# A change to a kernel

A Trainium2 kernel in Tile. Each change is traced through the code before it is run; then its result is given, and at the end why.

## The inputs

From the reference program:

~~~python
D_MODEL = 1024
BATCH = 1
SEQ = 256
DEPTH = 1
GRID_W = 64
CTX_LEN = 256
N_HEADS = 8
HEAD_DIM = 64
ATT_W = N_HEADS * HEAD_DIM
WIN_H = 8
WIN_W = 16
POOL_WINDOWS = (2, 4, 8, 16)
POOL_GROUPS = 4
POOL_DIM = 128
POOL_W = POOL_GROUPS * POOL_DIM
PROJ_W = 3 * ATT_W + POOL_W + 2 * D_MODEL
SPLIT_POINTS = (ATT_W, 2 * ATT_W, 3 * ATT_W, 3 * ATT_W + POOL_W, 3 * ATT_W + POOL_W + D_MODEL)
N_GROUPS = 4
EXPERTS_PER_GROUP = 8
N_EXPERTS = N_GROUPS * EXPERTS_PER_GROUP
TOP_K_EXPERT = 2
D_EXPERT = 512
N_MOD = 6
DEEPNORM_ALPHA = (2.0 * DEPTH) ** 0.25
DEEPNORM_BETA = (8.0 * DEPTH) ** -0.25
LN_EPS = 1e-5
NEG_INF = -1e30
kernel_name = "hybrid_natten_pool_hmoe_dit"
~~~

The reference program's inputs, by name, type and shape:

~~~text
x: float32 [1, 256, 1024]
c: float32 [1, 1024]
ctx: float32 [1, 256, 1024]
c_ctx: float32 [1024]
ln_in_g: float32 [1024]
ln_in_b: float32 [1024]
w_mod: float32 [1, 1024, 6144]
b_mod: float32 [1, 6144]
w_in: float32 [1, 1024, 4096]
rpb: float32 [1, 8, 15, 31]
w_pool_grp: float32 [1, 4, 128, 128]
pool_scale: float32 [1, 512]
w_attn_proj: float32 [1, 512, 1024]
w_pool_proj: float32 [1, 512, 1024]
w_out: float32 [1, 1024, 1024]
ln1_g: float32 [1, 1024]
ln1_b: float32 [1, 1024]
w_router_group: float32 [1, 1024, 4]
b_router_group: float32 [1, 4]
w_router_expert: float32 [1, 1024, 32]
b_router_expert: float32 [1, 32]
w_expert_gate: float32 [1, 32, 1024, 512]
w_expert_up: float32 [1, 32, 1024, 512]
w_expert_down: float32 [1, 32, 512, 1024]
ln2_g: float32 [1, 1024]
ln2_b: float32 [1, 1024]
~~~

## The kernel

This version passes the check below.

~~~python
from contextlib import ExitStack
import concourse.bass as bass
import concourse.tile as tile
from concourse import mybir
from concourse.bass import ds
from concourse._compat import with_exitstack
F32 = mybir.dt.float32
F32R = mybir.dt.float32r
BF = mybir.dt.bfloat16
I32 = mybir.dt.int32
AF = mybir.ActivationFunctionType
OP = mybir.AluOpType
AX = mybir.AxisListType
PSUM = bass.MemoryType.PSUM
D = 1024
KD = 8
T = 256
H = 8
NE = 32
FE = 512
CAP = 64
OV = 25
EG = 2
ALPHA = 2.0 ** 0.25
EPS = 1e-5
NEG = -1e30
WINS = (2, 4, 8, 16)
PIECES = (slice(0, 512), slice(512, 768), slice(768, 1024))
@with_exitstack
def block_kernel(ctx, tc, x, cx, cols, rows, gate_bias, bands, w_mod, w_in, bias, w_grp, w_attn, w_pool, w_out,
                 w_rg, w_re, b_r, w_gate, w_up, w_down, out):
    nc = tc.nc
    P = 128
    keep = ctx.enter_context(tc.tile_pool(name="keep", bufs=1))
    longs = ExitStack()
    N = longs.enter_context(tc.tile_pool(name="N", bufs=1))
    ring = ctx.enter_context(tc.tile_pool(name="ring", bufs=8, side="right"))
    ps = ctx.enter_context(tc.tile_pool(name="ps", bufs=1, space=PSUM))
    V = nc.vector
    def acc(name):
        return ps.tile([P, 512], F32, tag="acc", bufs=4, name=name)
    def two(name):
        return ps.tile([P, 512], F32, tag="two", bufs=2, name=name)
    def tmpb(name):
        return ps.tile([P, 512], F32, tag="tmp", bufs=2, name=name)
    def big(shape, name):
        return ring.tile(shape, F32, tag="big", name=name)
    def split(hi, lo, src, low=None):
        nc.scalar.copy(hi, src)
        (low or V).tensor_sub(lo, src, hi.bitcast(F32))
    def mm3(o, ws, i0, ms, j0, start, stop):
        for n, (a, b) in enumerate(((0, 0), (0, 1), (1, 0))):
            nc.tensor.matmul(o, lhsT=ws[a][i0], rhs=ms[b][j0], start=start and n == 0, stop=stop and n == 2,
                             skip_group_check=True)
    def flat(t):
        return t.rearrange("p a b -> p (a b)")
    ALL = slice(None)
    colt = keep.tile([P, 84], F32, name="colt")
    nc.sync.dma_start(colt, cols)
    G_IN, B_IN, B_SH, B_SC, C_LAT, C_CTX, L1G, L1B, B_SH2, B_SC2, P_SC = range(0, 88, 8)
    ident = keep.tile([P, P], F32, name="ident")
    nc.gpsimd.memset(ident, 1.0)
    nc.gpsimd.affine_select(ident, ident, pattern=[[1, P]], compare_op=OP.is_equal, fill=0.0, base=0,
                            channel_multiplier=-1)
    epst = keep.tile([P, 1], F32, name="epst")
    nc.gpsimd.memset(epst, EPS)
    selc = N.tile([P, 2], F32, name="selc")
    nc.gpsimd.tensor_add(selc, ident[:, 0:2], ident[:, 32:34])
    nc.gpsimd.tensor_add(selc, selc, ident[:, 64:66])
    nc.gpsimd.tensor_add(selc, selc, ident[:, 96:98])
    ones = N.tile([P, P], F32, name="ones")
    nc.gpsimd.memset(ones, 1.0)
    onesb = N.tile([P, P], BF, name="onesb")
    nc.gpsimd.memset(onesb, 1.0)
    before = N.tile([P, P], BF, name="before")
    nc.gpsimd.affine_select(before, onesb, pattern=[[1, P]], compare_op=OP.is_gt, fill=0.0, base=0,
                            channel_multiplier=-1)
    iota = keep.tile([P, CAP], F32, name="iota")
    nc.gpsimd.iota(iota, pattern=[[1, CAP]], base=1, channel_multiplier=0, allow_small_or_imprecise_dtypes=True)
    zeros = N.tile([P, 256], F32, name="zeros")
    nc.gpsimd.memset(zeros, 0.0)
    rev = N.tile([P, NE], F32, name="rev")
    nc.gpsimd.iota(rev, pattern=[[-1, NE]], base=NE, channel_multiplier=0, allow_small_or_imprecise_dtypes=True)
    hrow = [N.tile([P, D], F32, name=f"hrow{i}") for i in range(2)]
    g2b = keep.tile([P, D], F32, name="g2b")
    sil = N.tile([P, KD, 32], F32, name="sil")
    kv = keep.tile([P, 8, 512], F32, tag="k16", name="kv")
    kT, vr = kv[:, 0:4, :], kv[:, 4:8, :]
    xbs = ExitStack()
    XB = xbs.enter_context(tc.tile_pool(name="XB", bufs=2))
    wss = ExitStack()
    W = wss.enter_context(tc.tile_pool(name="W", bufs=4))
    xas = ExitStack()
    XA = xas.enter_context(tc.tile_pool(name="XA", bufs=2))
    gts = ExitStack()
    G = gts.enter_context(tc.tile_pool(name="G", bufs=1))
    atts = ExitStack()
    Q = atts.enter_context(tc.tile_pool(name="Q", bufs=1))
    S1 = atts.enter_context(tc.tile_pool(name="S1", bufs=2))
    ctxs = ExitStack()
    C = ctxs.enter_context(tc.tile_pool(name="C", bufs=2))
    def x4(X, name, dt=F32):
        return X.tile([P, D], dt, tag="x4", bufs=2, name=name)
    def moments(src, name):
        st = keep.tile([P, 2, 6], F32, tag="st", bufs=2, name=name + "st")
        for i in range(2):
            V.bn_stats(st[:, i, :], src[i])
        mv = keep.tile([P, 4], F32, tag="mv", bufs=4, name=name + "mv")
        V.bn_aggr(mv[:, 0:2], flat(st))
        nc.scalar.activation(mv[:, 2:3], mv[:, 1:2], AF.Sqrt, bias=epst, scale=1.0)
        V.reciprocal(mv[:, 3:4], mv[:, 2:3])
        return mv
    def halves(t):
        return [t[:, 512 * j:512 * j + 512] for j in range(2)]
    V.memset(sil, 0.0)
    for j, c0 in enumerate((C_LAT, C_CTX)):
        with tc.high_priority():
            nc.scalar.activation(sil[:, :, j], colt[:, c0:c0 + 8], AF.Silu)
    mu4 = N.tile([P, 4], F32, name="mu4")
    with tc.high_priority():
        nc.scalar.activation(mu4[:, 0:1], epst, AF.Sqrt)
    w_in_k = w_in.rearrange("(k p) f -> p k f", p=P)
    w_mod_k = w_mod.rearrange("(k p) f -> p k f", p=P)
    wqs, wms = {}, {}
    def load_mod(k):
        wms[k] = big([P, KD, 2, P], f"wm{k}")
        for s in range(2):
            nc.sync.dma_start(wms[k][:, :, s, :], w_mod_k[:, :, D * s + P * k:D * s + P * k + P])
    def load_qk(k):
        if k % 2 == 0:
            wqs[k] = wqs[k + 1] = big([P, 2, D], f"wq{k}")
        nc.sync.dma_start(wqs[k][:, k % 2, :], w_in_k[:, k, 0:D])
    xn = []
    load_mod(0)
    for i in range(4):
        t = x4((XA, XB)[i // 2], f"xn{i}")
        nc.sync.dma_start(t, (x if i < 2 else cx)[P * (i % 2):P * (i % 2) + P, :])
        xn.append(t)
    load_qk(0)
    def normalise(i):
        mv = moments(halves(xn[i]), f"x{i}")
        if i % 2:
            V.tensor_scalar(xn[i], xn[i], mv[:, 0:1], mv[:, 3:4], op0=OP.subtract, op1=OP.mult)
        else:
            V.scalar_tensor_tensor(mv[:, 2:3], mv[:, 0:1], -1.0, mv[:, 3:4], op0=OP.mult, op1=OP.mult)
            nc.scalar.activation(xn[i], xn[i], AF.Identity, bias=mv[:, 2:3], scale=mv[:, 3:4])
    def wsplit(src, name, low=None):
        hi = W.tile([P, 512], F32R, tag="whi", name=name + "h")
        lo = W.tile([P, 512], F32R, tag="wlo", name=name + "l")
        split(hi, lo, src, low)
        return hi, lo
    hL = G.tile([P, 2, KD, 256], F32R, name="hL")
    hC = C.tile([P, 2, KD, 256], F32R, bufs=1, name="hC")
    hTs = [(t[:, 0], t[:, 1]) for t in (hL, hC)]
    qa = [two(f"qa{i}") for i in range(2)]
    ka = [acc(f"ka{i}") for i in range(4)]
    bst = Q.tile([P, H, 6, 64], F32, name="bst")
    qT = Q.tile([P, 4, 256], F32, name="qT")
    def modulation(k):
        if k:
            load_mod(k)
            load_qk(k)
        wm = wms[k]
        pm = tmpb(f"pm{k}")
        for j in range(KD):
            g = j % 4
            nc.tensor.matmul(pm[32 * g:32 * g + 32, 0:256], lhsT=sil[:, j, :], rhs=wm[:, j], start=j < 4,
                             stop=j >= 4)
        pms = C.tile([P, 2, P], F32, tag="pms", name=f"pms{k}")
        V.tensor_copy(flat(pms), pm[:, 0:256])
        for s in range(2):
            nc.tensor.matmul(pm[:, 256 + 2 * s:258 + 2 * s], lhsT=pms[:, s, :], rhs=selc, start=True, stop=True)
        mc = C.tile([P, 2, 2], F32, tag="mc", name=f"mc{k}")
        V.tensor_scalar(mc[:, 0], pm[:, 256:258], colt[:, B_SH + k:B_SH + k + 1], None, op0=OP.add)
        V.tensor_scalar(mc[:, 1], pm[:, 258:260], colt[:, B_SC + k:B_SC + k + 1], 1.0, op0=OP.add, op1=OP.add)
        sc = C.tile([P, 2, 2], F32, tag="sc", name=f"sc{k}")
        V.scalar_tensor_tensor(sc[:, 0], mc[:, 1], colt[:, B_IN + k:B_IN + k + 1], mc[:, 0], op0=OP.mult,
                               op1=OP.add)
        V.tensor_scalar(sc[:, 1], mc[:, 1], colt[:, G_IN + k:G_IN + k + 1], None, op0=OP.mult)
        return sc
    def modulate(k, sc, js):
        pt = tmpb(f"pt{k}{js[0]}")
        hm = C.tile([P, 512], F32, tag="hm", name=f"hm{k}{js[0]}")
        for i in range(2 * js[0], 2 * js[-1] + 2):
            nc.tensor.transpose(pt[:, P * i:P * i + P], xn[i][:, P * k:P * k + P], ident)
        for j in js:
            hs = slice(256 * j, 256 * j + 256)
            V.tensor_scalar(hm[:, hs], pt[:, hs], sc[:, 1, j:j + 1], sc[:, 0, j:j + 1], op0=OP.mult, op1=OP.add)
            split(hTs[j][0][:, k, :], hTs[j][1][:, k, :], hm[:, hs])
    def queries_keys(k):
        ws = wsplit(wqs[k][:, k % 2, 0:512], f"wqs{k}")
        for m in range(4):
            mm3(qa[m // 2][:, 256 * (m % 2):256 * (m % 2) + 256], ws, (ALL, slice(P * m, P * m + P)),
                hTs[0], (ALL, k), k == 0 and m % 2 == 0, k == 7)
        ws = wsplit(wqs[k][:, k % 2, 512:1024], f"wks{k}")
        for m in range(4):
            for j in range(2):
                mm3(ka[m][:, 256 * j:256 * j + 256], ws, (ALL, slice(P * m, P * m + P)), hTs[j], (ALL, k),
                    k == 0 and j == 0, k == 7)
    sc0 = modulation(0)
    for i in range(2):
        normalise(i)
    modulate(0, sc0, (0,))
    for i in range(2, 4):
        normalise(i)
    modulate(0, sc0, (1,))
    for k in range(KD):
        if k + 1 < KD:
            modulate(k + 1, modulation(k + 1), (0, 1))
        queries_keys(k)
    for i in range(2):
        nc.scalar.activation(flat(qT[:, 2 * i:2 * i + 2, :]), qa[i], AF.Copy, scale=0.125)
    for m in range(4):
        V.tensor_copy(kT[:, m, :], ka[m])
    nc.sync.dma_start(bst, bias)
    for r in range(2):
        b = bst[64 * r:64 * r + 64]
        v = b[:, :, :, 0:48].rearrange("p h j c -> p (h j) c")
        nc.gpsimd.affine_select(v, v, pattern=[[0, 48], [1, 48]], compare_op=OP.is_ge, fill=NEG, base=8,
                                channel_multiplier=-1)
        v = b[:, :, :, 16:64].rearrange("p h j c -> p (h j) c")
        nc.gpsimd.affine_select(v, v, pattern=[[0, 48], [-1, 48]], compare_op=OP.is_ge, fill=NEG, base=7 - 16,
                                channel_multiplier=1)
    gin, bin_ = (N.tile([P, D], F32, tag=f"bc{i}", name=f"gb{i}") for i in range(2))
    for i, t in enumerate((gin, bin_)):
        nc.sync.dma_start(t, rows[:, D * i:D * i + D].to_broadcast([P, D]))
    for i in range(2):
        nc.gpsimd.tensor_mul(hrow[i], xn[i], gin)
        nc.gpsimd.tensor_add(hrow[i], hrow[i], bin_)
    G2c = keep.tile([P, KD], F32, name="G2c")
    B2c = keep.tile([P, KD], F32, name="B2c")
    shc = N.tile([P, KD], F32, name="shc")
    scc = N.tile([P, KD], F32, name="scc")
    gbias = N.tile([P, 2, 256], F32, name="gbias")
    for j in range(4):
        nc.sync.dma_start(gbias[32 * j:32 * j + 1], gate_bias[j:j + 1])
    sums = []
    def mod_sum(n, E=V):
        wm = big([P, KD, 256], f"wr{n}")
        nc.sync.dma_start(wm, w_mod_k[:, :, 2048 + 256 * n:2304 + 256 * n])
        ms = N.tile([P, 256], F32, tag="ms", bufs=2, name=f"ms{n}")
        if E is V:
            V.tensor_scalar(ms, wm[:, 0, :], sil[:, 0, 0:1], None, op0=OP.mult)
            for k in range(1, KD):
                V.scalar_tensor_tensor(ms, wm[:, k, :], sil[:, k, 0:1], ms, op0=OP.mult, op1=OP.add)
        else:
            E.tensor_mul(wm, wm, sil[:, :, 0:1].to_broadcast([P, KD, 256]))
            for h in (4, 2):
                E.tensor_add(wm[:, 0:h], wm[:, 0:h], wm[:, h:2 * h])
            E.tensor_add(ms, wm[:, 0], wm[:, 1])
        if n // 4 in (0, 3):
            p = 32 * (n % 4)
            E.tensor_add(ms[p:p + 1], ms[p:p + 1], gbias[p:p + 1, n // 12])
        sums.append((n, ms))
    def mod_use():
        if not sums:
            return
        n, ms = sums.pop(0)
        if n // 4 in (0, 3):
            pb = tmpb(f"pb{n}")[:, 0:256]
            nc.tensor.matmul(pb, lhsT=ones, rhs=ms, start=True, stop=True)
            nc.scalar.copy((g2b if n // 4 else g1b)[:, 256 * (n % 4):256 * (n % 4) + 256], pb)
            return
        pb = tmpb(f"pb{n}")[:, 0:2]
        for kk in range(2):
            nc.tensor.matmul(pb[:, kk:kk + 1], lhsT=ms.rearrange("q (p kk) -> q kk p", kk=2)[:, kk, :],
                             rhs=ones[:, 0:1], start=True, stop=True)
        c = slice(2 * (n % 4), 2 * (n % 4) + 2)
        def cc(base):
            return colt[:, base + 2 * (n % 4):base + 2 * (n % 4) + 2]
        if n // 4 == 1:
            V.tensor_add(shc[:, c], pb, cc(B_SH2))
        else:
            V.tensor_add(scc[:, c], pb, cc(B_SC2))
            V.scalar_tensor_tensor(G2c[:, c], scc[:, c], 1.0, cc(L1G), op0=OP.add, op1=OP.mult)
            V.scalar_tensor_tensor(B2c[:, c], scc[:, c], 1.0, cc(L1B), op0=OP.add, op1=OP.mult)
            V.tensor_add(B2c[:, c], B2c[:, c], shc[:, c])
    def scores(n):
        tt, h = n // 8, n % 8
        hr = slice(64 * (h % 2), 64 * (h % 2) + 64)
        s = two(f"s{n}")
        nc.tensor.matmul(s, lhsT=qT[hr, h // 2, P * tt:P * tt + P], rhs=kT[hr, h // 2, :], start=True, stop=True)
        sb = S1.tile([P, 512], F32, tag="sb", bufs=4, name=f"sb{n}")
        mx = S1.tile([P, 8], F32, tag="mx", bufs=6, name=f"mx{n}")
        V.tensor_tensor_reduce(sb[:, 0:256], s[:, 0:256], flat(bst[:, h, 2 - 2 * tt:6 - 2 * tt, :]), 1.0,
                               -3.0e38, OP.add, OP.max, mx[:, 0:1])
        V.tensor_tensor_reduce(sb[:, 256:512], s[:, 256:512], zeros, 1.0, mx[:, 0:1], OP.add, OP.max, mx[:, 1:2])
        V.tensor_scalar(mx[:, 2:3], mx[:, 1:2], -1.0, None, op0=OP.mult)
        nc.scalar.activation(sb, sb, AF.Exp, bias=mx[:, 2:3], scale=1.0, accum_out=mx[:, 3:4])
        V.reciprocal(mx[:, 4:5], mx[:, 3:4])
        V.tensor_scalar(sb, sb, mx[:, 4:5], None, op0=OP.mult)
        sbs[n] = sb
    def turn_p(n):
        sb = sbs.pop(n)
        pt = tmpb(f"ptt{n}")
        for j in range(4):
            nc.tensor.transpose(pt[:, P * j:P * j + P], sb[:, P * j:P * j + P], ident)
        t = S.tile([P, 4, P], F32, tag="pT", bufs=4, name=f"pT{n}")
        nc.scalar.copy(flat(t), pt)
        pTs[n] = t
    sbs, done = {}, [3]
    for n in range(done[0]):
        scores(n)
    g1b = N.tile([P, D], F32, tag="bc0", name="g1b")
    va = [acc(f"va{i}") for i in range(4)]
    for k in range(KD):
        if k % 4 == 0:
            wv = big([P, 4, 512], f"wv{k}")
            nc.sync.dma_start(wv, w_in_k[:, k:k + 4, 1024:1536])
        mod_use()
        if k % 2 == 1:
            mod_sum(k // 2)
        ws = wsplit(wv[:, k % 4, :], f"wvs{k}")
        for i in range(4):
            mm3(va[i], hTs[i // 2], (ALL, k, slice(P * (i % 2), P * (i % 2) + P)), ws, (ALL, ALL), k == 0, k == 7)
    mod_use()
    for i in range(4):
        nc.scalar.copy(vr[:, i, :], va[i])
    ctxs.close()
    scrs = ExitStack()
    S = scrs.enter_context(tc.tile_pool(name="S", bufs=2))
    yaT = [x4(XA, f"yaT{i}", F32R).rearrange("p (k t) -> p k t", k=4) for i in range(2)]
    pTs = {}
    for i in range(16):
        for n in range(done[0], min(i + 3, 16)):
            scores(n)
        done[0] = max(done[0], min(i + 3, 16))
        turn_p(i)
        if i % 2 == 0:
            continue
        tt, m = i // 8, i % 8 // 2
        ts = slice(P * tt, P * tt + P)
        if m == 0:
            mod_use()
        if m == 1:
            mod_sum(4 + tt, nc.gpsimd)
        po = tmpb(f"po{tt}{m}")
        for j in range(4):
            for r in range(2):
                nc.tensor.matmul(po[64 * r:64 * r + 64, 0:P],
                                 lhsT=vr[:, j, 128 * m + 64 * r:128 * m + 64 * r + 64], rhs=pTs[i - 1 + r][:, j, :],
                                 start=j == 0, stop=j == 3)
        split(yaT[0][:, m, ts], yaT[1][:, m, ts], po[:, 0:P])
    scrs.close()
    atts.close()
    B = gts.enter_context(tc.tile_pool(name="B", bufs=1))
    ring2 = ctx.enter_context(tc.tile_pool(name="ring2", bufs=4, side="right"))
    wpa = keep.tile([P, 4, D], F32, tag="k16", name="wpa")
    band = big([P, 4, 2, 256], "band")
    nc.sync.dma_start(band, bands)
    ur = B.tile([P, 2, 512], F32, name="ur")
    ua = [two(f"ua{i}") for i in range(2)]
    for k in range(KD):
        if k % 4 == 0:
            wu = big([P, 4, 512], f"wu{k}")
            nc.sync.dma_start(wu, w_in_k[:, k:k + 4, 1536:2048])
        mod_use()
        if k in (1, 4):
            mod_sum(6 + k // 4)
        ws = wsplit(wu[:, k % 4, :], f"wus{k}")
        for i in range(2):
            mm3(ua[i], hTs[0], (ALL, k, slice(P * i, P * i + P)), ws, (ALL, ALL), k == 0, k == 7)
    for i in range(2):
        nc.scalar.copy(ur[:, i, :], ua[i])
    wgt = B.tile([P, 4, P], F32, name="wgt")
    nc.sync.dma_start(wgt, w_grp.rearrange("g i o -> i g o"))
    ypT = [x4(XB, f"ypT{i}", F32R).rearrange("p (k t) -> p k t", k=4) for i in range(2)]
    for g in range(4):
        pp = tmpb(f"pp{g}")
        for i, t0, t1 in ((0, 0, 136), (1, 136, 256), (1, 120, 136)):
            nc.tensor.matmul(pp[:, t0:t1], lhsT=ur[:, i, P * g:P * g + P], rhs=band[:, g, i, t0:t1],
                             start=i == 0, stop=i == 1, skip_group_check=True)
        pd = B.tile([P, 256], F32, tag="pd", bufs=2, name=f"pd{g}")
        nc.scalar.copy(pd, pp[:, 0:256])
        pq = tmpb(f"pq{g}")
        nc.tensor.matmul(pq[:, 0:256], lhsT=wgt[:, g, :], rhs=pd, start=True, stop=True)
        py = B.tile([P, 256], F32, tag="pd", bufs=2, name=f"py{g}")
        nc.scalar.activation(py, pq[:, 0:256], AF.Copy, scale=colt[:, P_SC + g:P_SC + g + 1])
        split(ypT[0][:, g, :], ypT[1][:, g, :], py)
    sg = [ring2.tile([P, KD, 256], F32, tag="big2", name=f"sg{b}") for b in range(2)]
    for b in range(2):
        ga = [acc(f"ga{b}{i}") for i in range(4)]
        for k in range(KD):
            if k % 2 == 0:
                wg = big([P, 2, D], f"wg{b}{k}")
                nc.sync.dma_start(wg, w_in_k[:, k:k + 2, 2048 + D * b:2048 + D * b + D])
            for j in range(2):
                ws = wsplit(wg[:, k % 2, 512 * j:512 * j + 512], f"wgs{b}{k}{j}", nc.gpsimd if j > b else V)
                for m in range(4):
                    mm3(ga[2 * j + m // 2][:, 256 * (m % 2):256 * (m % 2) + 256], ws,
                        (ALL, slice(P * m, P * m + P)), hTs[0], (ALL, k), k == 0 and m % 2 == 0, k == 7)
            mod_use()
            if k in ((0, 2, 4, 6), (2, 5))[b]:
                mod_sum(8 + k // 2 if b == 0 else 12 + k // 4)
        for i in range(4):
            nc.scalar.activation(flat(sg[b][:, 2 * i:2 * i + 2, :]), ga[i], AF.Sigmoid)
    gts.close()
    ring3 = ctx.enter_context(tc.tile_pool(name="ring3", bufs=3, side="right"))
    for b, w in enumerate((w_attn, w_pool)):
        wk = w.rearrange("(k p) f -> p k f", p=P)
        pj = [acc(f"pj{b}{i}") for i in range(4)]
        for k in range(4):
            if k % 2 == 0:
                wp = big([P, 2, D], f"wp{b}{k}") if b else wpa[:, k:k + 2, :]
                nc.sync.dma_start(wp, wk[:, k:k + 2, :])
            for j in range(2):
                ws = wsplit(wp[:, k % 2, 512 * j:512 * j + 512], f"wps{b}{k}{j}")
                for m in range(4):
                    mm3(pj[2 * j + m // 2][:, 256 * (m % 2):256 * (m % 2) + 256], ws,
                        (ALL, slice(P * m, P * m + P)), (yaT, ypT)[b], (ALL, k),
                        k == 0 and m % 2 == 0, k == 3)
            mod_use()
            if k == 1:
                mod_sum(14 + b)
        if b == 0:
            xas.close()
            ring5 = ctx.enter_context(tc.tile_pool(name="ring5", bufs=1, side="right"))
        if b == 1:
            mT = keep.tile([P, 2, KD, 256], F32R, tag="k16", name="mT")
        for i in range(4):
            s = flat(sg[b][:, 2 * i:2 * i + 2, :])
            V.tensor_mul(s, pj[i], s)
            if b == 1:
                o = flat(sg[0][:, 2 * i:2 * i + 2, :])
                nc.gpsimd.tensor_add(o, o, s)
                split(flat(mT[:, 0, 2 * i:2 * i + 2, :]), flat(mT[:, 1, 2 * i:2 * i + 2, :]), o)
    rw = N.tile([P, D], F32, tag="bc1", name="rw")
    wr, GW, BW = (rw[:, 288 * i:288 * i + 288].rearrange("p (k e) -> p k e", k=KD) for i in range(3))
    wr4 = wr.rearrange("p (a b) e -> p a b e", a=4)
    for w, e in ((w_rg, slice(0, 4)), (w_re, slice(4, 36))):
        for a in range(4):
            nc.sync.dma_start(wr4[:, a, :, e], w.rearrange("(a p b) e -> a p b e", a=4, b=2)[a])
    V.tensor_mul(GW, wr, G2c.unsqueeze(2).to_broadcast([P, KD, 36]))
    V.tensor_mul(BW, wr, B2c.unsqueeze(2).to_broadcast([P, KD, 36]))
    gb = N.tile([P, 72], F32, name="gb")
    for i, t in enumerate((GW, BW)):
        V.tensor_reduce(gb[:, 36 * i:36 * i + 36], t.rearrange("p k e -> p e k"), axis=AX.X, op=OP.add)
    brow = N.tile([1, 36], F32, name="brow")
    nc.sync.dma_start(brow, b_r)
    V.tensor_add(gb[0:1, 36:72], gb[0:1, 36:72], brow)
    pgb = tmpb("pgb")[:, 0:72]
    nc.tensor.matmul(pgb, lhsT=ones, rhs=gb, start=True, stop=True)
    gbs = N.tile([P, 72], F32, name="gbs")
    V.tensor_copy(gbs, pgb)
    w_out_k = w_out.rearrange("(k p) f -> p k f", p=P)
    pls = [two(f"pl{i}") for i in range(2)]
    rT = [x4(XB, f"rT{j}").rearrange("p (k t) -> p k t", k=4) for j in range(2)]
    mT2 = (mT[:, 0], mT[:, 1])
    rst = [N.tile([P, 2, 6], F32, name=f"rst{i}") for i in range(2)]
    def logits(j, i):
        for k in range(4):
            nc.tensor.matmul(pls[i][:, 0:36], lhsT=rT[j][:, k, P * i:P * i + P], rhs=GW[:, 4 * j + k, :],
                             start=j == 0 and k == 0, stop=j == 1 and k == 3)
    for j in range(2):
        cs = slice(512 * j, 512 * j + 512)
        oa = [acc(f"oa{i}{j}") for i in range(2)]
        todo = []
        for k in range(KD):
            if k % 4 == 0:
                wo = big([P, 4, 512], f"wo{j}{k}")
                nc.sync.dma_start(wo, w_out_k[:, k:k + 4, cs])
            nc.gpsimd.tensor_mul(wo[:, k % 4, :], wo[:, k % 4, :], g1b[:, cs])
            ws = wsplit(wo[:, k % 4, :], f"wos{j}{k}")
            if k < 4:
                for i in range(2):
                    mm3(oa[i], mT2, (ALL, k, slice(P * i, P * i + P)), ws, (ALL, ALL), k == 0, False)
            else:
                todo.append((k, ws))
        for i in range(2):
            ts = slice(P * i, P * i + P)
            for k, ws in todo:
                mm3(oa[i], mT2, (ALL, k, ts), ws, (ALL, ALL), False, k == 7)
            h = hrow[i][:, cs]
            V.scalar_tensor_tensor(h, h, ALPHA, oa[i], op0=OP.mult, op1=OP.add)
            V.bn_stats(rst[i][:, j, :], h)
            pt = tmpb(f"pth{i}{j}")
            hv = h.rearrange("p (a q b) -> p a b q", a=2, b=2)
            for k in range(4):
                nc.tensor.transpose(pt[:, P * k:P * k + P], hv[:, k // 2, k % 2, :], ident)
            nc.scalar.copy(rT[j][:, :, ts], pt.rearrange("p (a b) -> p a b", a=4))
        if j == 0:
            for i in range(2):
                logits(0, i)
    wss.close()
    ring4 = ctx.enter_context(tc.tile_pool(name="ring4", bufs=2, side="right"))
    mvs = []
    for i in range(2):
        logits(1, i)
    xbs.close()
    ring6 = ctx.enter_context(tc.tile_pool(name="ring6", bufs=1, side="right"))
    lg = N.tile([P, 2, 36], F32, name="lg")
    hx = keep.tile([P, 2, 2, KD, P], F32R, tag="k16", name="hx")
    for i in range(2):
        mv = N.tile([P, 5], F32, name=f"rmv{i}")
        V.bn_aggr(mv[:, 0:2], flat(rst[i]))
        nc.scalar.activation(mv[:, 2:3], mv[:, 1:2], AF.Sqrt, bias=epst, scale=1.0)
        V.reciprocal(mv[:, 3:4], mv[:, 2:3])
        V.tensor_scalar(mv[:, 4:5], mv[:, 3:4], -1.0, None, op0=OP.mult)
        mvs.append(mv)
    for i in range(2):
        V.scalar_tensor_tensor(lg[:, i, :], gbs[:, 0:36], mvs[i][:, 0:1], pls[i][:, 0:36], op0=OP.mult, op1=OP.subtract)
        V.scalar_tensor_tensor(lg[:, i, :], lg[:, i, :], mvs[i][:, 4:5], gbs[:, 36:72], op0=OP.mult, op1=OP.add)
    for i in range(2):
        hv = [hx[:, a, i].rearrange("p (a b) q -> p a b q", a=4) for a in range(2)]
        z = N.tile([P, D], F32, tag=f"bc{i}", name=f"z{i}")
        V.tensor_tensor(mvs[i][:, 2:3], mvs[i][:, 0:1], mvs[i][:, 4:5], op=OP.mult)
        for o, v in ((hv[0], hrow[i].rearrange("p (a q b) -> p a b q", a=4, b=2)), (z, hrow[i])):
            nc.scalar.activation(o, v, AF.Identity, bias=mvs[i][:, 2:3], scale=mvs[i][:, 3:4])
        nc.gpsimd.tensor_sub(hv[1], z.rearrange("p (a q b) -> p a b q", a=4, b=2), hv[0].bitcast(F32))
    def rt(shape, name):
        return N.tile(shape, F32, name=name)
    def kt(shape, name):
        return keep.tile(shape, F32, name=name)
    def bc(a, n):
        return a.unsqueeze(2).to_broadcast([P, 2, n])
    def ttr(o, a, b, op, m):
        V.tensor_tensor_reduce(o, a, b, 1.0, -3.0e38, op, OP.max, m)
    warm = two("warm")
    for _ in range(3):
        nc.tensor.matmul(warm[0:36], lhsT=lg[:, 1, :], rhs=hrow[1][:, 0:512], start=True, stop=True)
    gm = rt([P, 2], "gm")
    V.tensor_reduce(gm, lg[:, :, 0:4], axis=AX.X, op=OP.max)
    g4 = rt([P, 2, 4], "g4")
    gx = rt([P, 2], "gx")
    V.tensor_tensor(g4, lg[:, :, 0:4], bc(gm, 4), op=OP.is_equal)
    for i in range(2):
        ttr(g4[:, i], g4[:, i], rev[:, NE - 4:NE], OP.mult, gx[:, i:i + 1])
    for i in range(2):
        V.tensor_scalar(g4[:, i], g4[:, i], gx[:, i:i + 1], -3.0e38, op0=OP.not_equal, op1=OP.mult)
    se = [rt([P, 2, NE], f"se{j}") for j in range(2)]
    mm = rt([P, 2, 2], "mm")
    for i in range(2):
        ttr(se[0][:, i].rearrange("p (g e) -> p g e", g=4), lg[:, i, 4:36].rearrange("p (g e) -> p g e", g=4),
            g4[:, i, :].unsqueeze(2).to_broadcast([P, 4, 8]), OP.add, mm[:, i, 0:1])
    eq = [rt([P, 2, NE], f"eq{j}") for j in range(2)]
    oh = [kt([P, 2, NE], f"oh{j}") for j in range(2)]
    ox = rt([P, 2, 2], "ox")
    asg = N.tile([P, 2, NE], BF, name="asg")
    for j in range(2):
        V.tensor_tensor(eq[j], se[j], bc(mm[:, :, j], NE), op=OP.is_equal)
        for i in range(2):
            ttr(eq[j][:, i], eq[j][:, i], rev, OP.mult, ox[:, i, j:j + 1])
        for i in range(2):
            if j == 0:
                V.tensor_scalar(oh[0][:, i], eq[0][:, i], ox[:, i, 0:1], -3.0e38, op0=OP.is_equal, op1=OP.mult)
            else:
                V.scalar_tensor_tensor(asg[:, i], eq[1][:, i], ox[:, i, 1:2], oh[0][:, i], op0=OP.is_equal,
                                       op1=OP.add)
        if j == 0:
            for i in range(2):
                ttr(se[1][:, i], se[0][:, i], oh[0][:, i], OP.add, mm[:, i, 1:2])
            for i in range(2):
                V.tensor_scalar(oh[0][:, i], eq[0][:, i], ox[:, i, 0:1], None, op0=OP.is_equal)
    for i in range(2):
        V.tensor_scalar(oh[1][:, i], eq[1][:, i], ox[:, i, 1:2], None, op0=OP.is_equal)
    E = nc.gpsimd
    ge = kt([P, 2, 4], "ge")
    E.tensor_sub(ge, lg[:, :, 0:4], bc(gm, 4))
    nc.scalar.activation(ge, ge, AF.Exp)
    gs = kt([P, 2, 2], "gs")
    E.tensor_add(gs, ge[:, :, 0:2], ge[:, :, 2:4])
    E.tensor_add(gs[:, :, 0], gs[:, :, 0], gs[:, :, 1])
    ee = kt([P, 2], "ee")
    E.tensor_sub(ee, mm[:, :, 1], mm[:, :, 0])
    nc.scalar.activation(ee, ee, AF.Exp)
    dn = kt([P, 2], "dn")
    E.tensor_mul(dn, ee, gs[:, :, 0])
    E.tensor_add(dn, dn, gs[:, :, 0])
    pw = kt([P, 2, 2], "pw")
    V.reciprocal(pw[:, :, 0], dn)
    E.tensor_mul(pw[:, :, 1], pw[:, :, 0], ee)
    comb = keep.tile([P, 2, NE], F32, name="comb")
    E.tensor_mul(comb, oh[0], bc(pw[:, :, 0], NE))
    E.tensor_mul(oh[1], oh[1], bc(pw[:, :, 1], NE))
    E.tensor_add(comb, comb, oh[1])
    pos = keep.tile([P, 2, NE], F32, name="pos")
    for i in range(2):
        pl = tmpb(f"pc_{i}")
        if i == 1:
            nc.tensor.matmul(pl[:, 0:NE], lhsT=onesb, rhs=asg[:, 0, :], start=True, stop=False)
        nc.tensor.matmul(pl[:, 0:NE], lhsT=before, rhs=asg[:, i, :], start=i == 0, stop=True)
        V.scalar_tensor_tensor(pos[:, i, :], pl[:, 0:NE], 1.0, asg[:, i, :], op0=OP.add, op1=OP.mult)
    pl = tmpb("pcnt")
    for i in range(2):
        nc.tensor.matmul(pl[:, 0:NE], lhsT=onesb, rhs=asg[:, i, :], start=i == 0, stop=i == 1)
    cnt = keep.tile([P, 1], I32, name="cnt")
    V.tensor_reduce(cnt, pl[:, 0:NE], axis=AX.X, op=OP.max)
    longs.close()
    M = ctx.enter_context(tc.tile_pool(name="M", bufs=2))
    ring7 = ctx.enter_context(tc.tile_pool(name="ring7", bufs=1, side="right"))
    pinned = [True]
    def pin(ins):
        return tc.keep_in_program_order(ins) if pinned[0] else ins
    def mm(*a, **k):
        return pin(nc.tensor.matmul(*a, **k))
    def tr(*a):
        return pin(nc.tensor.transpose(*a))
    def dispatch(n, posv, combv, io, tag):
        w = n * CAP
        OH = keep.tile([P, 2, EG * CAP], F32R, tag="OH", name="OH" + tag)[:, :, 0:w]
        OG = M.tile([P, 2, w], F32, tag="OG", name="OG" + tag)
        for i in range(2):
            o = OH[:, i, :].rearrange("p (e s) -> p e s", e=n)
            V.tensor_tensor(o, io.unsqueeze(1).to_broadcast([P, n, CAP]),
                            posv[:, i, :].unsqueeze(2).to_broadcast([P, n, CAP]), op=OP.is_equal)
        for i in range(2):
            o = OH[:, i, :].rearrange("p (e s) -> p e s", e=n)
            V.tensor_tensor(OG[:, i, :].rearrange("p (e s) -> p e s", e=n), o.bitcast(F32),
                            combv[:, i, :].unsqueeze(2).to_broadcast([P, n, CAP]), op=OP.mult)
        xg = M.tile([P, KD, w], F32, tag="xg", name="xg" + tag)
        def step(k2):
            pd = tmpb("pd" + tag + str(k2))
            for kk in range(2):
                k = 2 * k2 + kk
                for a in range(4):
                    mm(pd[:, w * kk:w * kk + w], lhsT=hx[:, a % 2, a // 2, k, :],
                                     rhs=OH[:, a // 2, :], start=a == 0, stop=a == 3)
                src = pd[:, w * kk:w * kk + w]
                if kk:
                    nc.scalar.activation(xg[:, k, :], src, AF.Identity, bias=B2c[:, k:k + 1], scale=G2c[:, k:k + 1])
                else:
                    V.tensor_scalar(xg[:, k, :], src, G2c[:, k:k + 1], B2c[:, k:k + 1], op0=OP.mult, op1=OP.add)
        return xg, OG, step
    def gate_up(xg, c0, wgu, tag, mid=None):
        gu = two("gu" + tag).rearrange("p (a b) -> p a b", a=2)
        for k in range(KD):
            if mid:
                mid(k)
            w = wgu(k)
            for f in range(2):
                mm(gu[64 * f:64 * f + 64], lhsT=xg[:, k, c0:c0 + CAP],
                                 rhs=w[:, :, 256 * f:256 * f + 256], start=k == 0, stop=k == 7)
        si = M.tile([P, 256], F32, tag="si", bufs=1, name="si" + tag)
        nc.scalar.activation(si, gu[:, 0, :], AF.Silu)
        V.tensor_mul(si, gu[:, 1, :], si)
        return si
    def turn(si, tag):
        pt = tmpb("pat" + tag)
        for m in range(2):
            tr(pt[:, P * m:P * m + P], si[:, P * m:P * m + P], ident)
        aT = M.tile([P, 2, 2, CAP], F32, tag="aT", bufs=2, name="aT" + tag)
        nc.scalar.copy(aT.rearrange("p a b c -> p (a b c)"), pt[:, 0:256])
        return aT
    def down(aT, wd, ypt, par, tag, part=None):
        y = tmpb("y" + tag) if part is None else part[0]
        for f in range(4) if part is None else part[1]:
            w = wd(f)
            for d in range(2):
                mm(y[64 * d:64 * d + 64], lhsT=aT[:, f % 2, f // 2, :],
                                 rhs=w[:, 512 * d:512 * d + 512], start=f == 0, stop=f == 3)
        if f != 3:
            return
        yp = ypt()
        for d in range(2):
            V.tensor_mul(yp[64 * par:64 * par + 64, 512 * d:512 * d + 512], y[64 * d:64 * d + 64],
                         g2b[64 * d:64 * d + 64, 512 * d:512 * d + 512])
        return yp
    def spread_back(OG, c0, n, tag):
        po = tmpb("pot" + tag)
        for i in range(2):
            tr(po[0:n, P * i:P * i + P], OG[:, i, c0:c0 + n], ident)
        OT = M.tile([P, 256], F32, tag="OT", bufs=1, name="OT" + tag)
        V.tensor_copy(OT[0:n], po[0:n, 0:256])
        return OT
    r1, r2, r3, r4 = (ring, "big"), (ring2, "big2"), (ring3, "big3"), (ring4, "big4")
    order = [r2] * 2 + [r3] * 3 + [r1] * 4 + [r2] * 2 + [r1] * 4 + [r4] * 2 + [(ring6, "big6"), (ring7, "big7")]
    order.insert(5, (ring5, "big5"))
    slot = [0]
    def wtile(shape, name):
        r, t = order[slot[0] % 20]
        slot[0] += 1
        return r.tile(shape, F32, tag=t, name=name)
    def load_gate_up(e, between=None):
        ts = []
        for q in range(4):
            if between and q == 3:
                between()
            t = wtile([P, 2, 2, 512], f"wgu{e}_{q}")
            for s, w in enumerate((w_gate, w_up)):
                nc.sync.dma_start(t[:, s], w[e].rearrange("(a p b) f -> a p b f", a=4, b=2)[q])
            ts.append(t)
        return lambda k: ts[k // 2][:, :, k % 2, :]
    def load_down(e):
        ts = []
        for q in range(2):
            t = wtile([P, 2, D], f"wd{e}_{q}")
            wk = w_down[e].rearrange("(k p) f -> p k f", p=P)
            for c in PIECES if e == NE - 1 and q == 1 else (ALL,):
                nc.sync.dma_start(t[:, :, c], wk[:, 2 * q:2 * q + 2, c])
            ts.append(t)
        return lambda f: ts[f // 2][:, f % 2, :]
    ya = [[acc(f"ya{i}{d}") for d in range(2)] for i in range(2)]
    def group(e0, n):
        es = slice(e0, e0 + n)
        return dispatch(n, pos[:, :, es], comb[:, :, es], iota, f"d{e0}")
    def overflow():
        with tc.For_i(0, NE, 1) as ev:
            pe = M.tile([P, 2, 2], F32, tag="pe", bufs=1, name="pe")
            V.tensor_copy(pe[:, 0, :].unsqueeze(2), pos[:, :, ds(ev, 1)])
            V.tensor_copy(pe[:, 1, :].unsqueeze(2), comb[:, :, ds(ev, 1)])
            def wgu(k):
                t = M.tile([P, 2, 512], F32, tag="yp", bufs=1, name=f"owg{k}")
                for s, w in enumerate((w_gate, w_up)):
                    nc.gpsimd.dma_start(t[:, s:s + 1, :],
                                      w[ds(ev, 1)].rearrange("o (a p b) f -> p (o a) b f", a=4, b=2)[:, k // 2, k % 2:k % 2 + 1, :])
                return t
            def wd(f):
                t = M.tile([P, 1, D], F32, tag="yp", bufs=1, name=f"owd{f}")
                nc.gpsimd.dma_start(t, w_down[ds(ev, 1)].rearrange("o (k p) f -> p (o k) f", p=P)[:, f:f + 1, :])
                return t[:, 0, :]
            for b in range(1, T // CAP):
                io = M.tile([P, CAP], F32, tag="io", bufs=1, name=f"io{b}")
                V.tensor_scalar(io, iota, float(CAP * b), None, op0=OP.add)
                xg, OG, step = dispatch(1, pe[:, 0, :].unsqueeze(2), pe[:, 1, :].unsqueeze(2), io, f"o{b}")
                si = gate_up(xg, 0, wgu, f"o{b}", lambda k: k % 2 or step(k // 2))
                yp = down(turn(si, f"o{b}"), wd, lambda: M.tile([P, D], F32, tag="yp", bufs=1, name=f"ypo{b}"), 0, f"o{b}")
                OT = spread_back(OG, 0, CAP, f"o{b}")
                for i in range(2):
                    for d in range(2):
                        cs = slice(512 * d, 512 * d + 512)
                        po = tmpb(f"po{b}{i}{d}")
                        mm(po, lhsT=OT[0:CAP, P * i:P * i + P], rhs=yp[0:CAP, cs], start=True,
                                         stop=True)
                        V.tensor_add(res[:, i, cs], res[:, i, cs], po)
    def two_rows(i, name):
        r, t = wtile([P, 2, D], name + "r"), wtile([P, 2, D], name)
        nc.sync.dma_start(r[0:1], rows[:, D * i:D * i + 2 * D])
        for j in range(2):
            for d in range(2):
                c = slice(512 * d, 512 * d + 512)
                nc.gpsimd.partition_broadcast(t[:, j, c], r[0:1, j, c])
        return t
    def first_residual():
        r = wtile([P, 2, D], "res")
        l1 = two_rows(2, "l1")
        for i in range(2):
            o = r[:, i]
            a, b = (hx[:, j, i].rearrange("p (a b) q -> p a b q", a=4).bitcast(F32) for j in range(2))
            V.tensor_add(o.rearrange("p (a q b) -> p a b q", a=4, b=2), a, b)
            V.scalar_tensor_tensor(o, o, ALPHA, l1[:, 0], op0=OP.mult, op1=OP.mult)
            V.scalar_tensor_tensor(o, l1[:, 1], ALPHA, o, op0=OP.mult, op1=OP.add)
        return r
    loaded, groups, acts, outs = {}, {}, {}, {}
    def last_two(e):
        wds = [[], []]
        def ld(i, q):
            t = wtile([P, 2, D], f"wd{e + i}_{q}")
            wk = w_down[e + i].rearrange("(k p) f -> p k f", p=P)
            for c in PIECES if i and q else (ALL,):
                nc.sync.dma_start(t[:, :, c], wk[:, 2 * q:2 * q + 2, c])
            wds[i].append(t)
        gus = [load_gate_up(e), load_gate_up(e + 1, lambda: ld(0, 0))]
        for i, q in ((0, 1), (1, 0), (1, 1)):
            ld(i, q)
        loaded[e], loaded[e + 1] = ((gus[i], lambda f, ts=wds[i]: ts[f // 2][:, f % 2, :]) for i in range(2))
    def load_ahead(e):
        if e < NE - 2:
            loaded[e] = (load_gate_up(e), load_down(e))
        elif e == NE - 2:
            last_two(e)
    def finish(e, part=None):
        if e % 2 == 0 and e // 2 not in outs:
            OG = groups[e // 2][1]
            outs[e // 2] = (spread_back(OG, 0, 2 * CAP, f"e{e}"), M.tile([P, D], F32, tag="yp", bufs=1, name=f"yp{e}"))
        yp = outs[e // 2][1]
        down(acts[e], loaded[e][1], lambda: yp, e % 2, f"e{e}", part)
    def gather_pair(g):
        OT, yp = outs[g]
        for i in range(2):
            for d in range(2):
                mm(ya[i][d], lhsT=OT[:, P * i:P * i + P], rhs=yp[:, 512 * d:512 * d + 512],
                                 start=g == 0, stop=False)
    load_ahead(0)
    load_ahead(1)
    groups[0] = group(0, EG)
    acts_in = {}
    def ahead(g):
        if g not in groups:
            groups[g] = group(EG * g, EG)
            for k2 in range(4):
                groups[g][2](k2)
    for e in range(NE):
        if e == OV - 1:
            res = first_residual()
        load_ahead(e + 2)
        if e == NE - 4:
            l2 = two_rows(4, "l2")
        ahead(e // 2)
        def mid(k):
            if e == 0 and k % 2 == 0:
                groups[0][2](k // 2)
            if e == NE - 1 and k == 1:
                acts[e - 1] = turn(acts_in.pop(e - 1), f"e{e - 1}")
            if e == NE - 1 and k == 6:
                finish(e - 1, (y30, (0, 1)))
        if e == NE - 1:
            y30 = tmpb(f"ye{e - 1}")
        si = gate_up(groups[e // 2][0], CAP * (e % 2), loaded[e][0], f"e{e}", mid)
        if e == NE - 2:
            gather_pair(e // 2 - 1)
            acts_in[e] = si
        elif e == NE - 1:
            finish(e - 1, (y30, (2, 3)))
            acts[e] = turn(si, f"e{e}")
        else:
            if e % 2 == 0 and e and e != OV + 1:
                gather_pair(e // 2 - 1)
            if e % 2 == 1 and e != OV:
                ahead(e // 2 + 1)
            acts[e] = turn(si, f"e{e}")
            finish(e)
            if e == OV:
                gather_pair(e // 2)
        if e == OV:
            most = nc.values_load(cnt[0:1, 0:1], min_val=0, max_val=T)
            with tc.If(most > CAP):
                pinned[0] = False
                overflow()
                pinned[0] = True
        if e == OV + 1:
            for i in range(2):
                for d in range(2):
                    mm(ya[i][d], lhsT=ident, rhs=res[:, i, 512 * d:512 * d + 512], start=False,
                                     stop=False)
    aT = acts[NE - 1]
    wd = loaded[NE - 1][1]
    OT, yp = outs[NE // 2 - 1]
    ys = [t(f"yl{n}") for n, t in enumerate((two, two, tmpb))]
    def piece(n, fs):
        c, y = PIECES[n], ys[n]
        w = (c.stop - c.start) // 2
        for f in fs:
            for d in range(2):
                mm(y[64 * d:64 * d + 64, 0:w], lhsT=aT[:, f % 2, f // 2, :],
                                 rhs=wd(f)[:, c.start + w * d:c.start + w * d + w], start=f == 0, stop=f == 3)
        if fs[-1] == 3:
            for d in range(2):
                o = slice(c.start + w * d, c.start + w * d + w)
                V.tensor_mul(yp[64:128, o], y[64 * d:64 * d + 64, 0:w], g2b[64 * d:64 * d + 64, o])
    def gather(n):
        c = PIECES[n]
        for i in range(2):
            mm(ya[i][c.start // 512][:, c.start % 512:c.start % 512 + c.stop - c.start],
                             lhsT=OT[:, P * i:P * i + P], rhs=yp[:, c], start=False, stop=n != 1)
    for n in range(3):
        piece(n, (0, 1))
    for n in range(3):
        piece(n, (2, 3))
        if n:
            gather(n - 1)
    gather(2)
    l2g, l2b = l2[:, 0], l2[:, 1]
    fx = tc.keep_in_program_order
    fin = keep.tile([P, 2, D], F32, tag="k16", name="fin")
    mvs = []
    for i in range(2):
        st = M.tile([P, 4, 6], F32, name=f"fst{i}", bufs=1)
        for j in range(4):
            V.bn_stats(st[:, j, :], ya[i][j // 2][:, 256 * (j % 2):256 * (j % 2) + 256])
        mv = M.tile([P, 5], F32, name=f"fmv{i}", bufs=1)
        V.bn_aggr(mv[:, 0:2], flat(st))
        nc.scalar.activation(mv[:, 2:3], mv[:, 1:2], AF.Sqrt, bias=epst, scale=1.0)
        V.reciprocal(mv[:, 3:4], mv[:, 2:3])
        mvs.append(mv)
    for i in range(2):
        for d in range(2):
            cs = slice(512 * d, 512 * d + 512)
            f = fin[:, i, cs]
            fx(V.scalar_tensor_tensor(f, ya[i][d], mvs[i][:, 0:1], l2g[:, cs], op0=OP.subtract, op1=OP.mult))
            if i == 0:
                nc.scalar.activation(f, f, AF.Copy, scale=mvs[i][:, 3:4])
                fx(nc.gpsimd.tensor_add(f, f, l2b[:, cs]))
            else:
                fx(V.scalar_tensor_tensor(f, f, mvs[i][:, 3:4], l2b[:, cs], op0=OP.mult, op1=OP.add))
            fx(nc.sync.dma_start(out[P * i:P * i + P, cs], f))
def kernel(**inputs):
    import numpy as np
    import concourse.bacc as bacc
    from concourse.bass_utils import run_bass_kernel_spmd as run
    a = {k: np.asarray(v) for k, v in inputs.items()}
    def col(v):
        return np.asarray(v).reshape(-1, 128).T
    def pair(v):
        return np.asarray(v).reshape(4, 128, 2).transpose(1, 0, 2).reshape(128, 8)
    b_mod = a["b_mod"][0]
    arrays = {}
    arrays["x"] = a["x"][0]
    arrays["ctx"] = a["ctx"][0]
    arrays["cols"] = np.concatenate(
        [col(a["ln_in_g"]), col(a["ln_in_b"]), col(b_mod[0:1024]), col(b_mod[1024:2048]), col(a["c"][0]),
         col(a["c_ctx"]), pair(a["ln1_g"][0]), pair(a["ln1_b"][0]), pair(b_mod[3072:4096]), pair(b_mod[4096:5120]),
         col(a["pool_scale"][0])], axis=1)
    arrays["rows"] = np.concatenate(
        [a["ln_in_g"], a["ln_in_b"], a["ln1_g"][0], a["ln1_b"][0], a["ln2_g"][0], a["ln2_b"][0]])[None]
    arrays["gate_bias"] = np.stack([b_mod[2048:3072].reshape(4, 256), b_mod[5120:6144].reshape(4, 256)], axis=1)
    s, t = np.arange(256)[:, None], np.arange(256)[None, :]
    bands = []
    for w in WINS:
        lo, hi = np.maximum(t - w // 2, 0), np.minimum(t + w // 2, 256)
        bands.append(((s >= lo) & (s < hi)) / np.float32(hi - lo) - (s == t))
    arrays["bands"] = np.stack(bands).astype(np.float32).reshape(4, 2, 128, 256).transpose(2, 0, 1, 3)
    arrays["w_mod"] = a["w_mod"][0]
    arrays["w_in"] = a["w_in"][0]
    qc = np.arange(64)
    col_off = np.clip(qc[None, :] - qc[:, None], -15, 15) + 15
    row_off = np.arange(6)[None, :] + 5 - np.arange(2)[:, None]
    rpb = a["rpb"][0]
    bias = rpb[:, row_off[:, :, None, None], col_off[None, None]]
    arrays["bias"] = bias.transpose(1, 3, 0, 2, 4).reshape(128, 8, 6, 64)
    for n in ("w_pool_grp", "w_attn_proj", "w_pool_proj", "w_out", "w_router_group", "w_router_expert"):
        arrays[n] = a[n][0]
    arrays["b_r"] = np.concatenate([a["b_router_group"][0], a["b_router_expert"][0]])[None]
    for n in ("w_expert_gate", "w_expert_up", "w_expert_down"):
        arrays[n] = a[n][0]
    nc = bacc.Bacc("TRN2", target_bir_lowering=False, num_devices=1)
    feed, args = {}, []
    for n, v in arrays.items():
        v = np.ascontiguousarray(v)
        feed[f"in_{n}_dram"] = v
        args.append(nc.dram_tensor(f"in_{n}_dram", v.shape, mybir.dt.from_np(v.dtype), kind="ExternalInput").ap())
    args.append(nc.dram_tensor("out_0_dram", (T, D), F32, kind="ExternalOutput").ap())
    with tile.TileContext(nc) as tc:
        block_kernel(tc, *args)
    r = run(nc, [feed], core_ids=[0])
    return r.results[0]["out_0_dram"].reshape(1, T, D)
~~~

## The check

Each version is built for the chip and then run in the instruction-level simulator with its race detector on. The run must end, and the outputs must be finite and agree with the reference within bounds. A version can fail by a data race, a semaphore race, a deadlock, NaN or inf, wrong values, a read of memory that it has not written, or a refusal by the build. The simulator fills memory that was never written with NaN and refuses most reads of bytes that still belong to an earlier tile. Tile gives a tile its slot at its first write; tiles of one tag take their slots in the order in which the code first writes them, while other ready work may be reordered; a deadlock over slots is found when the kernel is built.

## Change 1, to the kernel above

~~~diff
--- before.py
+++ after.py
@@ -588,7 +588,7 @@
     longs.close()
     M = ctx.enter_context(tc.tile_pool(name="M", bufs=2))
     ring7 = ctx.enter_context(tc.tile_pool(name="ring7", bufs=1, side="right"))
-    pinned = [True]
+    pinned, half = [False], []
     def pin(ins):
         return tc.keep_in_program_order(ins) if pinned[0] else ins
     def mm(*a, **k):
@@ -642,13 +642,15 @@
         nc.scalar.copy(aT.rearrange("p a b c -> p (a b c)"), pt[:, 0:256])
         return aT
     def down(aT, wd, ypt, par, tag, part=None):
-        y = tmpb("y" + tag) if part is None else part[0]
-        for f in range(4) if part is None else part[1]:
+        y = half.pop() if half else tmpb("y" + tag)
+        fs = part or range(4)
+        for f in fs:
             w = wd(f)
             for d in range(2):
                 mm(y[64 * d:64 * d + 64], lhsT=aT[:, f % 2, f // 2, :],
                                  rhs=w[:, 512 * d:512 * d + 512], start=f == 0, stop=f == 3)
         if f != 3:
+            half.append(y)
             return
         yp = ypt()
         for d in range(2):
@@ -762,14 +764,13 @@
         if e % 2 == 0 and e // 2 not in outs:
             OG = groups[e // 2][1]
             outs[e // 2] = (spread_back(OG, 0, 2 * CAP, f"e{e}"), M.tile([P, D], F32, tag="yp", bufs=1, name=f"yp{e}"))
-        yp = outs[e // 2][1]
+        OT, yp = outs[e // 2]
         down(acts[e], loaded[e][1], lambda: yp, e % 2, f"e{e}", part)
-    def gather_pair(g):
-        OT, yp = outs[g]
-        for i in range(2):
-            for d in range(2):
-                mm(ya[i][d], lhsT=OT[:, P * i:P * i + P], rhs=yp[:, 512 * d:512 * d + 512],
-                                 start=g == 0, stop=False)
+        if e % 2 == 1:
+            for i in range(2):
+                for d in range(2):
+                    mm(ya[i][d], lhsT=OT[:, P * i:P * i + P], rhs=yp[:, 512 * d:512 * d + 512],
+                                     start=e == 1, stop=e == NE - 1)
     load_ahead(0)
     load_ahead(1)
     groups[0] = group(0, EG)
@@ -785,44 +786,37 @@
         load_ahead(e + 2)
         if e == NE - 4:
             l2 = two_rows(4, "l2")
-        ahead(e // 2)
         def mid(k):
             if e == 0 and k % 2 == 0:
                 groups[0][2](k // 2)
-            if e == NE - 1 and k == 1:
+            if e - 1 in acts_in and k == 1:
                 acts[e - 1] = turn(acts_in.pop(e - 1), f"e{e - 1}")
+            if e - 1 in acts and k == 2:
+                if e != NE - 1:
+                    finish(e - 1)
             if e == NE - 1 and k == 6:
-                finish(e - 1, (y30, (0, 1)))
-        if e == NE - 1:
-            y30 = tmpb(f"ye{e - 1}")
-        si = gate_up(groups[e // 2][0], CAP * (e % 2), loaded[e][0], f"e{e}", mid)
-        if e == NE - 2:
-            gather_pair(e // 2 - 1)
-            acts_in[e] = si
-        elif e == NE - 1:
-            finish(e - 1, (y30, (2, 3)))
-            acts[e] = turn(si, f"e{e}")
-        else:
-            if e % 2 == 0 and e and e != OV + 1:
-                gather_pair(e // 2 - 1)
-            if e % 2 == 1 and e != OV:
-                ahead(e // 2 + 1)
-            acts[e] = turn(si, f"e{e}")
+                finish(e - 1, (0, 1))
+        if e == 31:
+            pinned[0] = True
+        if e % 2 == 0 and e:
+            ahead(e // 2)
+        acts_in[e] = gate_up(groups[e // 2][0], CAP * (e % 2), loaded[e][0], f"e{e}", mid)
+        if e in (0, OV):
+            acts[e] = turn(acts_in.pop(e), f"e{e}")
             finish(e)
-            if e == OV:
-                gather_pair(e // 2)
+        if e % 2 == 1 and e != OV and e + 1 < NE:
+            ahead(e // 2 + 1)
         if e == OV:
             most = nc.values_load(cnt[0:1, 0:1], min_val=0, max_val=T)
             with tc.If(most > CAP):
-                pinned[0] = False
                 overflow()
-                pinned[0] = True
         if e == OV + 1:
             for i in range(2):
                 for d in range(2):
                     mm(ya[i][d], lhsT=ident, rhs=res[:, i, 512 * d:512 * d + 512], start=False,
                                      stop=False)
-    aT = acts[NE - 1]
+    finish(NE - 2, (2, 3))
+    aT = turn(acts_in.pop(NE - 1), f"e{NE - 1}")
     wd = loaded[NE - 1][1]
     OT, yp = outs[NE // 2 - 1]
     ys = [t(f"yl{n}") for n, t in enumerate((two, two, tmpb))]
@@ -846,11 +840,8 @@
         piece(n, (0, 1))
     for n in range(3):
         piece(n, (2, 3))
-        if n:
-            gather(n - 1)
-    gather(2)
+        gather(n)
     l2g, l2b = l2[:, 0], l2[:, 1]
-    fx = tc.keep_in_program_order
     fin = keep.tile([P, 2, D], F32, tag="k16", name="fin")
     mvs = []
     for i in range(2):
@@ -866,13 +857,13 @@
         for d in range(2):
             cs = slice(512 * d, 512 * d + 512)
             f = fin[:, i, cs]
-            fx(V.scalar_tensor_tensor(f, ya[i][d], mvs[i][:, 0:1], l2g[:, cs], op0=OP.subtract, op1=OP.mult))
+            V.scalar_tensor_tensor(f, ya[i][d], mvs[i][:, 0:1], l2g[:, cs], op0=OP.subtract, op1=OP.mult)
             if i == 0:
                 nc.scalar.activation(f, f, AF.Copy, scale=mvs[i][:, 3:4])
-                fx(nc.gpsimd.tensor_add(f, f, l2b[:, cs]))
+                nc.gpsimd.tensor_add(f, f, l2b[:, cs])
             else:
-                fx(V.scalar_tensor_tensor(f, f, mvs[i][:, 3:4], l2b[:, cs], op0=OP.mult, op1=OP.add))
-            fx(nc.sync.dma_start(out[P * i:P * i + P, cs], f))
+                V.scalar_tensor_tensor(f, f, mvs[i][:, 3:4], l2b[:, cs], op0=OP.mult, op1=OP.add)
+            nc.sync.dma_start(out[P * i:P * i + P, cs], f)
 def kernel(**inputs):
     import numpy as np
     import concourse.bacc as bacc
~~~

### Trace

1. Hunks in order.
- `pinned, half = [False], []`: PE instructions of the expert phase are unpinned from the start.
- `down`: `y` (tag `tmp`, bufs 2) comes from `half` if a half result waits there; `part` is now only the f list.
- `finish`: after an odd expert it also issues the four gather matmuls into `ya` (tag `acc`), with start at e == 1.
- `mid`: at k == 1 turns the previous expert, at k == 2 finishes it. Touches `aT` (bufs 2), `tmp`, `yp` (bufs 1), `OT` (bufs 1).
- Loop: pin from e == 31; turn and finish at once only for e in (0, OV); `ahead` moved.
- The overflow block loses its pin toggles.
- Tail: `finish(NE - 2, (2, 3))`, a late turn of 31, `gather(n)` in the piece loop, and `fx` dropped.

2. `half`. With `part` None, f ends at 3, so nothing is pushed. With (0, 1), f ends at 1 and y30 is pushed. `finish(NE - 2, (2, 3))` pops it; between the two calls gate_up(31) continues and no other `down` runs. Start is at f == 0, stop at f == 3, all on the same tile. Consistent.

3. First trips. At e=0, `mid` at k = 0, 2, 4, 6 runs the group 0 steps; -1 is in neither dict. Then gate_up stores `acts_in[0]`; `if e in (0, OV)` turns it and `finish(0)` creates OT0 and yp0 and fills yp0 rows 0:64. At e=1, k=1: 0 was popped from `acts_in`, so no turn. At k=2 the test is `if e - 1 in acts`; `acts[0]` exists and nothing ever deletes from `acts`. So `finish(0)` runs a second time. `e // 2 not in outs` is false, so OT0 and yp0 are reused; `down` recomputes the same rows. 0 is even, so no gather follows. Are its weights still held? Load 3 takes tile numbers 18 to 23, which displace 0 to 3; expert 0's down tiles are 4 and 5, which are displaced only by load 4 at e=2. The repeat is harmless in value.

4. Ordinary trip, e=2: k=1 turns 1, k=2 finishes 1: rows 64:128 of yp0, then gather with start=True on each `ya` bank, the first writes there. At e=3, finish(2) writes OT and yp anew after the gather of pair 0 was issued in the text. One slot each suffices. `si` has bufs 1: si(e) is written after turn(e-1) at k=1 of the same gate_up. `aT` has at most two live. No cycle in these trips.

5. Dispatch buffers: after e=1, `ahead(1)` takes the second xg and OG; OG0 was last read by spread_back at finish(0). Later pairs alternate over two slots: `ahead(2)` after e=3 wants xg0's slot, whose last reader is gate_up(1). Closed by bufs=2 of M.

6. Now OV = 25. At e=25, k=1 turns 24, k=2 runs finish(24): OT12, yp12. After gate_up, `e in (0, OV)` gives `acts[25] = turn(...)` and `finish(25)`: down into yp12 rows 64:128 and, as 25 is odd, the four gathers. Then `tc.If(most > CAP)` with `overflow()`.

7. Does e=26 repeat it as e=1 did? 25 was popped from `acts_in`, but `25 in acts` holds at k == 2 and `e != NE - 1`, so `finish(25)` runs again. It writes yp12 again, reads acts[25], and reads OT12 and yp12 in four more `start=False` gathers. Value effect: the outputs of experts 24 and 25 enter `ya` twice. That alone would be finite wrong values.

8. But what stands between the two calls? `overflow()` is traced in between, whatever the counts are. Its tiles include `tag="yp", bufs=1` (owg0 onward, owd, ypo) and, through spread_back, `tag="OT"`, bufs 1. The yp12 and OT12 tiles are released only after all their accessors, and those now include the down and gathers of e=26, after the If. So owg0's first write needs the yp slot, and that slot needs the e=26 gathers.

9. Could the second finish(25) be scheduled ahead of the If? Its `down` writes a fresh `y` of tag `tmp`, and the first writes of one tag go in code order. That tile comes after all of overflow's `tmp` tiles: pd, pat, y, pot and po. Overflow's pot is followed by OT's write, its pat and y follow gate_up, and gate_up needs owg0 in the `yp` slot. So the second `y` waits on overflow tiles, which wait on the yp12 slot, which waits on the V.tensor_mul and gathers fed by the second `y`. The cycle closes without relying on the If being one unit. Pinning plays no part, and the input plays no part, since slots are handed out at build.

10. Other places, briefly. At e=26 the `res` matmuls follow as before; load 28 displaces numbers 151 to 156, which are expert 25's tiles and `res`, all read within e=26, and gate_up(26) does not need load 28. Around e=31: k=1 turns 30, k=6 creates OT15 and yp15 after finish(29) at e=30; y30 and the po of spread_back fit two `tmp` slots. The last gathers: `finish(31)` is never called, so `stop=e == NE - 1` is never true there; the tail `gather` supplies stop. `gather(n)` directly after piece n reads the yp columns that piece n wrote, a tracked dependence. Dropping `fx` removes only a fixed order; operands are unchanged.

11. Ranking: the slot cycle over `yp` and `OT` between the first finish(25), overflow and the repeated finish(25) is met while the kernel is built, on every schedule. The doubled pair 12 would show only in a run that the build would not permit. The forecast is a deadlock over slots, with wrong values as the alternative if the build somehow released yp12 early.

Verdict before the run: it deadlocks (chance of passing: 4 in 100).

### Result

The version deadlocked.

~~~text
DeadlockException: Deadlock detected!
Tile owg0_5230 (needed by I-5193, BassTileConditionalBlock from kernel.py::811) is waiting for a slot of tag 'yp' of pool 'M' (bufs=1); all of that tag's slots are held by yp24_5132.
Tile wgu28_3_5635 (needed by I-5636, InstDMACopy from kernel.py::682) is waiting for a slot of tag 'big' of pool 'ring' (bufs=8); all of that tag's slots are held by wd25_0_4934, wd25_1_4936, wd27_0_5113, wgu27_1_5104, wgu27_2_5107, wgu27_3_5110, wgu28_1_5629, wgu28_2_5632.
Tile wgu29_0_5732 (needed by I-5733, InstDMACopy from kernel.py::682) is waiting for a slot of tag 'big4' of pool 'ring4' (bufs=2); all of that tag's slots are held by res_5031, wd28_1_5640.
Tile wgu29_2_5738 (needed by I-5739, InstDMACopy from kernel.py::682) is waiting for a slot of tag 'big7' of pool 'ring7' (bufs=1); all of that tag's slots are held by wgu26_0_5045.
Tile wgu29_3_5741 (needed by I-5742, InstDMACopy from kernel.py::682) is waiting for a slot of tag 'big2' of pool 'ring2' (bufs=4); all of that tag's slots are held by wd27_1_5115, wgu26_1_5048, wgu26_2_5051, wgu28_0_5626.
Tile wd29_1_5746 (needed by I-5747, InstDMACopy from kernel.py::691) is waiting for a slot of tag 'big3' of pool 'ring3' (bufs=3); all of that tag's slots are held by wd26_0_5057, wd26_1_5059, wgu26_3_5054.
Tile wgu30_2_5847 (needed by I-5848, InstDMACopy from kernel.py::682) is waiting for a slot of tag 'big5' of pool 'ring5' (bufs=1); all of that tag's slots are held by wgu27_0_5101.
If the tiles on a line above must be live at the same time, raise bufs= for their tag or give some of them another tag.
  line 913, in kernel: with tile.TileContext(nc) as tc:
~~~

## Trying a fix

Steps 7 to 9 found it: `owg0_5230`, needed by the If, waits for the one `yp` slot, which `yp24_5132` holds for the repeated finish(25). The lines on `wgu28_3` to `wgu30_2` are likely followers. The guard also drops the same repeat for expert 0 (step 3).

~~~diff
--- before.py
+++ after.py
@@ -792,5 +792,5 @@
             if e - 1 in acts_in and k == 1:
                 acts[e - 1] = turn(acts_in.pop(e - 1), f"e{e - 1}")
-            if e - 1 in acts and k == 2:
+            if e - 1 in acts and e - 1 not in (0, OV) and k == 2:
                 if e != NE - 1:
                     finish(e - 1)
~~~

Experts 0 and 25 are finished once, so yp24 and its OT have their last readers before the If, and pair 12 enters ya once. The delayed down now reads wd28 in trip 29, after l2 has been asked for in its slots, but nothing up to that read needs l2. Unpinned TensorE order remains the main risk: two groups share each pd bank, and their order rests on Tile's queue order. Chance of passing: 84 in 100.

The patched version passed the check.

The pass confirms that one finish each for experts 0 and 25 cures the fault. It adds no order and gives up only the repeats; the pin at e == 31 stays. The guard for expert 0 was not tested alone. "asked for in its slots" is too exact for wd28: tag `big4` has two slots, so `l2` may get `wgu29_0`'s. The patched version was not run on a chip.

## Why change 1 failed

A tile's slot is freed only after every access to it that the code traces, wherever that access stands, and slots are handed out while the kernel is built, so neither the expert counts nor the branch taken at run time matters. A second `finish(25)` after the If therefore keeps the one `yp` slot from `overflow()`, which stands before it. In the earlier kernel, `finish(e)` ran once for each of experts 0 to 29, with expert 30 split in two parts, and `gather_pair(e // 2)` preceded the If.

On a chip. The build stops while the instructions are being ordered, so no program exists and nothing reaches a chip.

The trace in hindsight. Steps 7 to 9 decided it, and the message confirms the slot wait; the tile that the trace calls yp12 is `yp24` there. For `res` (156) step 10 is inexact: the message shows `wd28_1` in `big4` beside `res`, so load 28 took the other slot of that tag and it is `wgu29_0` that waits.

The `tmp` ordering in step 9 rests on the first-write rule; the message neither prints nor contradicts it. `OT` is likewise unnamed. The second fault, pair 12 gathered twice, never showed in a run; the patched version lacks it because the guard skips the repeat. The harmless repeat of `finish(0)` goes as well.

To carry over. When a change defers work through a dictionary and keeps an immediate path for special trips, check that the deferred test excludes what the immediate path has already done, by a removed entry or by a guard, and look between the two calls for new tiles of a tag whose slots are all held by tiles that the second call still uses; one slot, as here, is the simplest case.
